# A change to a kernel

A Trainium2 kernel in raw Bass. Each change is traced through the code before it is run; then its result is given, and at the end why.

## The inputs

From the reference program:

~~~python
D_MODEL = 1024
BATCH = 1
SEQ = 512
DEPTH = 1
EPS = 1e-6
NEG_INF = -1e30
FORCE_SCORE = 1e4
N_BRANCH = 3
GMLP_WIDTH = 1024
GMLP_GROUPS = 4
GMLP_GROUP_DIM = GMLP_WIDTH // GMLP_GROUPS
GMLP_CHUNK = 128
NSA_HEADS = 16
NSA_KV_GROUPS = 4
NSA_HEAD_DIM = 64
NSA_HPG = NSA_HEADS // NSA_KV_GROUPS
NSA_Q_WIDTH = NSA_HEADS * NSA_HEAD_DIM
NSA_KV_WIDTH = NSA_KV_GROUPS * NSA_HEAD_DIM
CMP_BLOCK = 32
CMP_STRIDE = 16
CMP_HIDDEN = 256
SEL_BLOCK = 64
SEL_TOP_N = 16
WINDOW = 512
NSA_Q_CHUNK = 64
RNN_WIDTH = 1024
RNN_HEADS = 16
RNN_HEAD_DIM = RNN_WIDTH // RNN_HEADS
CONV_WIDTH = 4
LRU_C = 8.0
D_FF = -(-8 * D_MODEL // (3 * 256)) * 256
IN_SPLITS = (GMLP_WIDTH, GMLP_WIDTH, NSA_Q_WIDTH, 6 * NSA_KV_WIDTH, N_BRANCH * NSA_HEADS, RNN_WIDTH, RNN_WIDTH, N_BRANCH * D_MODEL)
D_IN = sum(IN_SPLITS)
DEPTH_2 = 2
ATT_PATTERNS = ((128, 1), (512, 4), (2048, 16))
N_ATT_GROUPS = 3
ATT_HEADS_PER_GROUP = 4
ATT_HEAD_DIM = 128
ATT_OUT = ATT_HEADS_PER_GROUP * ATT_HEAD_DIM
def setup_inputs(seed=0):
    out = dict(first_inputs(seed))
    for name, value in second_inputs(seed + 1).items():
        if name != "x":
            out[name + "_2"] = value
    return out
def setup_inputs(seed=0):
    import zlib
    import numpy as np
    out = dict(_drawn_inputs(seed))
    spreads = {}
    factors = {'gmlp_ln_g': 2.895,
     'gmlp_ln_b': 3.111,
     'nsa_pe_k': 8.0,
     'rnn_ba': 6.623,
     'rnn_bx': 4.555,
     'norm_w_2': 8.0,
     'b_ada_2': 8.0,
     'ret_gn_w_2': 8.0,
     'final_norm_w_2': 5.71}
    for name, (base, spread) in spreads.items():
        noise = np.random.default_rng([zlib.crc32(name.encode()), seed]).standard_normal(out[name].shape)
        drawn = base * np.exp(spread * noise) if base else spread * noise
        out[name] = __import__('jax').numpy.asarray(drawn.astype(out[name].dtype))
    for name, factor in factors.items():
        out[name] = (out[name] * factor).astype(out[name].dtype)
    return out
~~~

## The kernel

This version passes the check below. Parts that the changes do not touch are left out, as marked.

~~~python
import numpy as np
import concourse.bass as bass
from concourse import mybir
from contextlib import ExitStack
S = 512
D = 1024
KT = D // 128
TT = S // 128
D_FF = 2816
FT = D_FF // 128
EPS = 1e-6
NEG = -1e30
# ... lines 13 to 27 left out
R0 = 72
# ... lines 29 to 34 left out
        self.sem, self.step, self.n, self.at = sem, step, 0, {}
    def __call__(self, *key):
        return self.named(key)
    def named(self, *keys):
        self.n += self.step
        for key in keys:
            assert self.at.setdefault(key, self.n) == self.n, key
        return self.sem, self.step
    def by(self, *key):
        return self, self.at.get(key, 0) if Signal.counting else self.at[key]
    def now(self):
        return self, self.n
class Counted:
    def then_inc(self, sem, step):
        return self
    def wait_ge(self, sem, value):
        pass
# ... lines 52 to 64 left out
def f(ap):
    return ap.bitcast(F32)
# ... lines 67 to 93 left out
    def __init__(self, name, sqs, acc, before=None, by="dve"):
        self.name, self.sqs, self.acc, self.before, self.by = name, sqs, acc, before, by
# ... lines 96 to 108 left out
def program(nc, A, out):
# ... lines 110 to 117 left out
    def at(name, kb, shape, dt=F32):
        return nc.alloc_sbuf_tensor_at(name, shape, dt, offset=base + int(round(kb * 1024)))
    banks = [ctx.enter_context(nc.psum_tensor(f"bank{i}", [128, 512], F32)) for i in range(8)]
# ... lines 121 to 138 left out
    sq = [at(f"sq{i}", R0 + 64 + 2 * i, [128, 512]) for i in range(6)]
    ht = by_half(*(at(f"ht{i}", R0 + 104 + 2 * i, [128, 512]) for i in range(4)))
    w1 = [at(f"w1{x}", R0 + 16 * i, [128, 16, 256]) for i, x in enumerate("kv")]
    E = [at(f"E{x}", R0 + 32 + 4 * i, [128, 4, 256]) for i, x in enumerate("kv")]
    blk = [at(f"blk{x}", R0 + 40 + 8 * i, [128, 16, 4, 32]) for i, x in enumerate("kv")]
# ... lines 144 to 150 stand in the diff
    RG = at("RG", R0 + 80, [128, KT, 512])
    xs = [(at(f"xs_hi{i}", o, [128, 512], F32R), at(f"xs_lo{i}", o + 2, [128, 512], F32R))
          for i, o in enumerate((R0 + 80, R0 + 84, R0 + 88))]
    Yhi = at("Yhi", R0, [128, KT, 512], F32R)
    Ylo = at("Ylo", R0 + 16, [128, KT, 512], F32R)
    KS = [[at(f"KS{g}{odd}", R0 + 32 + 8 * g + 4 * odd, [128, 2, 512], F32R) for odd in range(2)] for g in range(2)]
    VS = [at(f"VS{g}", R0 + 48 + 8 * g, [128, TT, 2, 2, 128], F32R) for g in range(2)]
    U = at("U", R0 + 64, [128, KT, 512])
    VT = at("VT", R0 + 96, [128, TT, D])
    wst = at("wst", R0 + 128, [128, 4, 128])
    bs = at("bs", R0 + 130, [128, 4, 128])
    rw = at("rw", R0 + 132, [128, 4, 128])
    keep = at("keep", R0 + 135, [128, 128])
    mix = [at(f"mix{i}", R0 + 112 + 2 * i, [128, TT, 128]) for i in range(2)]
    mt = [at(f"mt{i}", R0 + 116 + .5 * i, [128, 128]) for i in range(2)]
# ... lines 166 to 180 stand in the diff
    tmp = at("tmp", R0 + 132, [128, 512])
    MShi = at("MShi", R0 + 32, [128, KT, 512], F32R)
    MSlo = at("MSlo", R0 + 48, [128, KT, 512], F32R)
    mod = at("mod", 5, [128, 2, 24])
# ... lines 185 to 214 left out
    PB = [at(f"PB{i}", R0 + 80 + 7.5 * i, [128, 1920]) for i in range(2)]
# ... lines 216 to 264 left out
    norm_sums, cmp_sums, gmlp_sums = signal("norm_sums"), signal("cmp_sums"), signal("gmlp_sums")
    cmp_scored, scored, turned_, valued = signal("cmp_scored"), signal("scored"), signal("turned"), signal("valued")
# ... lines 267 to 269 left out
    act_norm, act_soft, act_cmp, act_rnn = signal("act_norm"), signal("act_soft"), signal("act_cmp"), signal("act_rnn")
    act_kqv, act_rg, act_gmlp, act_nsa = signal("act_kqv"), signal("act_rg"), signal("act_gmlp"), signal("act_nsa")
    act_merge, act_mod, act_o, act_ffn = signal("act_merge"), signal("act_mod"), signal("act_o"), signal("act_ffn")
    act_rot, act_att, act_ret, act_proj = signal("act_rot"), signal("act_att"), signal("act_ret"), signal("act_proj")
    ready0, dve_norm, dve_soft, dve_cmp = signal("ready0"), signal("dve_norm"), signal("dve_soft"), signal("dve_cmp")
    dve_rnn, dve_kqv, dve_rg, dve_gmlp = signal("dve_rnn"), signal("dve_kqv"), signal("dve_rg"), signal("dve_gmlp")
    dve_nsa, dve_merge, dve_mod, dve_o = signal("dve_nsa"), signal("dve_merge"), signal("dve_mod"), signal("dve_o")
# ... lines 277 to 279 left out
    pool_norm, pool_nsa, pool_att, pool_ret = signal("pool_norm"), signal("pool_nsa"), signal("pool_att"), signal("pool_ret")
    class Order:
        def __init__(self, e):
            self.e, self.passed = e, {}
        def wait_ge(self, *points):
            for s, value in flat(points):
                if self.passed.get(s, 0) < value:
                    self.e.wait_ge(s.sem, value)
                    self.passed[s] = value
# ... lines 289 to 342 left out
        def tile(self, calm=False):
# ... lines 344 to 353 left out
            first = k - k % self.parts[s]
# ... lines 355 to 400 left out
        def product_t(self, X, key, width, spots, evac, tokens=lambda x, t: x[:, 128 * t:128 * t + 128]):
# ... lines 402 to 425 left out
        def halves(self, parts, before=None, after=None, deep=1, early=2):
# ... lines 427 to 499 left out
        def normed(self, c, N, x_ready, hs, scale, shift, H_free, *before, by=None, gap=0):
            gone = [None] * len(hs)
            h = c.start // 256
            def rest(k, odd):
# ... lines 504 to 626 left out
        def evac_k(self, gp, br):
            def evac(o, done, c):
                self.keys_high(gp, br, o, done)
                def low():
                    self.keys_low(gp, br, o)
                    yield 1
# ... lines 633 to 706 left out
        def two(self, u):
            gp, i, pp, odd = SUBS[u]
            if self.q_there[4 * gp + 2 * pp + 1] and u not in self.twos:
# ... lines 710 to 717 left out
        def low(self, key, b, src, hi, lo, *points):
            def high():
                self.high_part(key, src, hi, points)
                self.soon.append([2, rest])
            def rest():
                self.low_part(key, src, hi, lo)
                self.split_there.add(key)
                self.freed[b] = [dve_nsa.by("low", *key)]
                self.spots.append(b)
            self.soon.append([1, high])
        def cmp_scores(self, gp, i):
# ... lines 729 to 735 left out
            self.freed[b] = [dve_nsa.by("cmp sum", gp, i)]
            self.spots.append(b)
            yield 1
            self.cmp_weights(gp, i)
        def cmp_turned(self, gp, i, pp):
# ... lines 741 to 747 stand in the diff
            self.two(u)
            if u + 1 < len(SUBS):
                self.two(u + 1)
            had, last = [], []
            def least():
                b, n = had.pop(0)
                self.least(u, n, b)
                self.freed[b] = [dve_nsa.by("least", u, n)]
# ... lines 756 to 773 left out
        def turned(self, u, s):
# ... lines 775 to 777 left out
            self.low(("pt", u, s), b, banks[b][:, :].rearrange("p (b n) -> p b n", b=2), pt_hi[k][:, :, :], pt_lo[k][:, :, :],
                     turned_.by("pt", u, s), self.pt_free[k], self.spare_free)
            return u, s, k
        def valued_(self, u, s, k):
            gp, i, pp, odd = SUBS[u]
# ... lines 783 to 786 left out
            ob = self.o_at
            self.times(u, s, k, ob, self.freed[ob])
            self.pt_free[k] = valued.by("pt", u, s)
            if s < i:
                return
            v, j = 2 * (4 * gp + i) + pp, 4 * gp + 2 * pp
            while ("ct", v) not in self.split_there:
# ... lines 794 to 1084 left out
        def walk(self):
# ... lines 1086 to 1144 left out
            for u in range(len(SUBS) + 2):
# ... lines 1146 to 1150 left out
                if u < len(SUBS):
                    gp, i, pp, odd = SUBS[u]
# ... lines 1153 to 1260 left out
        def rotations(self, norm_done):
# ... lines 1262 to 1264 left out
            for i, (period, bits, count) in enumerate(((8192 * np.pi, 6, 9), (2 * np.pi, 10, 5), (2 * np.pi, 10, 5))):
                self.angle_turns(i, period)
                rest = period
# ... lines 1268 to 1372 left out
    SUBS = [(gp, i, pp, odd) for gp in range(2) for i in range(TT) for pp in range(2) for odd in range(2)]
# ... lines 1374 to 1376 left out
    START = [sum(WIDTH[:n]) for n in range(8)]
# ... lines 1378 to 1441 left out
    class Pe(Order):
        def mm(self, o, lhs, rhs, start, stop):
            return self.e.matmul(o, lhs, rhs, start=start, stop=stop)
# ... lines 1445 to 1472 left out
        def row_sums(self, N, h, o, parts, bank_free):
# ... lines 1474 to 1478 left out
            ins.then_inc(*norm_sums("rows", N.name, h))
        def row_spread(self, N, h, o, root, bank_free):
            self.wait_ge(dve_norm.by("inverse", N.name, h), ident_in.by(0), bank_free)
            self.mm(o[:, 0:128], root[:, 0:1].broadcast_to([128, 128]), ident[:, :], True, True)
            self.mm(o[:, 128:256], root[:, 1:2].broadcast_to([128, 128]), ident[:, :], True, True).then_inc(
                *norm_sums("spread", N.name, h))
        def cmp_hidden(self, x, n, j, b, bank_free):
            self.wait_ge(dve_cmp.by("block", x, 15), w1_in[x].by(0), bank_free)
            ins = self.mm(banks[b][:, 0:128], w1[x][:, j, 128 * n:128 * n + 128], blk[x][:, j, :, :], j == 0, j == 15)
            if j == 15:
                ins.then_inc(*cmp_sums("hid", x, n))
        def cmp_keys(self, b, bank_free):
            self.wait_ge(act_cmp.by("hid", 0, 1), w2_in[0].by(0), bank_free)
            self.mm(banks[b][0:64, 0:128], w2[0][:, 0, :], hid[0][:, 0, :], True, False)
            self.mm(banks[b][0:64, 0:128], w2[0][:, 1, :], hid[0][:, 1, :], False, True).then_inc(*cmp_sums("key"))
        def cmp_values(self, b, bank_free):
            self.wait_ge(act_cmp.by("hid", 1, 1), w2_in[1].by(0), bank_free)
            for g in range(4):
                for n in range(2):
                    ins = self.mm(banks[b][0:32, 64 * g:64 * g + 64], hid[1][:, n, 32 * g:32 * g + 32], w2[1][:, n, :], n == 0, n == 1)
            ins.then_inc(*cmp_sums("value"))
# ... lines 1500 to 1503 left out
        def mix_sums(self, b, bank_free):
            self.wait_ge(dve_gmlp.by("causal", 3), ready0.by("ones"), bank_free)
            for g in range(4):
                ins = self.mm(banks[b][:, 128 * g:128 * g + 128], ones[:, :], wst[:, g, :], True, True)
            ins.then_inc(*gmlp_sums("rows"))
        def mix_chunks(self, n, b, bank_free):
            for t in range(TT):
                self.wait_ge(dve_gmlp.by("normed", t), bank_free)
                ins = self.mm(banks[b][:, 128 * t:128 * t + 128], VT[:, t, 128 * n:128 * n + 128], wst[:, n // 2, :], True, True)
            ins.then_inc(*gmlp_sums("mixed", n))
        def cmp_qk(self, gp, i, h, b, bank_free):
            q = (slice(0, 128), 4 * gp + h, slice(128 * i, 128 * i + 128))
            self.wait_ge(act_kqv.by("q", 4 * gp + h), dve_kqv.by("q", 4 * gp + h), dve_cmp.by("key", 3), bank_free)
            self.mm(banks[b][:, 128 * h:128 * h + 128], Yhi[q], kc[:, gp, :], True, False)
            ins = self.mm(banks[b][:, 128 * h:128 * h + 64], Ylo[q], kc[:, gp, 0:64], False, True)
            if h == 3:
                ins.then_inc(*cmp_scored(gp, i))
        def cmp_turn(self, gp, i, pp, b, bank_free):
            n = 4 * gp + i
            self.wait_ge(pool_nsa.by("cmp", gp, i), bank_free, ident_in.by(0))
            for h in range(2):
                ins = self.transpose(banks[b][0:64, 128 * h:128 * h + 128], C1[n % 2][:, 64 * (2 * pp + h):64 * (2 * pp + h) + 64])
# ... lines 1526 to 1538 stand in the diff
                for h in range(2):
                    ins = self.transpose(banks[b][:, 256 * br + 128 * h:256 * br + 128 * h + 128], PP[u % 3][:, h, br, 128 * s:128 * s + 128])
            ins.then_inc(*turned_("pt", u, s))
        def times(self, u, s, k, ob, bank_free):
            gp, i, pp, odd = SUBS[u]
            o = banks[ob][:, 0:256]
            self.wait_ge(act_nsa.by("high", "pt", u, s), dve_kqv.by("v", gp, 3), bank_free)
            for br in range(2):
                self.mm(o, VS[gp][:, s, br, odd, :], pt_hi[k][:, br, :], s == 0 and br == 0, False)
                self.wait_ge(dve_nsa.by("low", "pt", u, s))
                ins = self.mm(o, VS[gp][:, s, br, odd, :], pt_lo[k][:, br, :], False, False)
# ... lines 1550 to 1561 stand in the diff
                ins = self.transpose(banks[b][:, 128 * s:128 * s + 128], vfB[i][:, 128 * s:128 * s + 128])
            ins.then_inc(*att_turned("v", L, hh))
        def att_qk(self, L, hh, n, b, first, final, bank_free):
            q, k, x = qB[hh % 2][0], kB[hh % 2][0], slice(128 * n, 128 * n + 128)
            half_ = 0 if hh else 256
            self.wait_ge(act_att.by("q", L, hh, 0, half_), dve_att.by("q", L, hh, 0, half_), dve_att.by("k", L, hh, 0, half_), bank_free)
            if n == 0:
                o = banks[b][:, 0:256].rearrange("p (s n) -> p s n", s=2)
                self.mm(o, q[0][:, x], k[:, :, x], True, False)
                ins = self.mm(o[:, 0, :], q[1][:, x], k[:, 0, x], False, False)
            else:
                keys, col = slice(128 * n - 128, 128 * n + 128), 0 if first else 256
                ins = self.mm3(banks[b][:, col:col + 256], (q[0][:, x], q[1][:, x]), (k[:, 0, keys], k[:, 1, keys]), first, final)
            if final:
                ins.then_inc(*att_scored(L, hh, n))
        def att_qk_dilated(self, L, hh, n, b, bank_free):
            x = slice(128 * (n - 4), 128 * (n - 4) + 128)
            for g in (1, 2):
# ... lines 1580 to 1583 left out
                self.mm(o, q[0][:, x], k[:, :, x], g == 1, False)
                ins = self.mm(o[:, 0, :], q[1][:, x], k[:, 0, x], False, g == 2)
# ... lines 1586 to 1595 left out
        def att_times_near(self, L, hh, x, k, ob, bank_free):
            i2, c = hh % 2, 0
            self.wait_ge(act_att.by("t", L, hh, x), dve_att.by("v0", L, hh), bank_free, dve_att.by("t", L, hh, x))
            for g, s, have in PACKS[x]:
                n, y = 128 * len(have), have[0][1]
                ins = self.mm3(banks[ob][:, 128 * y:128 * y + n], (vB[i2][0][:, s, :], vB[i2][1][:, s, :]),
# ... lines 1602 to 1604 left out
        def att_times_dilated(self, L, hh, x, k, ob, bank_free):
# ... lines 1606 to 1634 left out
    class Act(Order):
        def put(self, o, a, func=ACT.Copy, **kw):
            return self.e.activation(o, a, func, **kw)
# ... lines 1638 to 1643 left out
        def square(self, q, x, key, scale, by, points):
            if by is None:
                self.wait_ge(*points)
                self.put(q, x, ACT.Square, scale=scale).then_inc(*act_norm("square", *key))
        def root(self, N, h, o, small_, free):
            self.wait_ge(norm_sums.by("rows", N.name, h), ready0.by("eps"), free)
            self.put(small_, o, ACT.Sqrt, scale=1. / D, bias=eps[:, :]).then_inc(*act_norm("root", N.name, h))
        def h_rounded(self, N, k, c, t, shift, points):
            h = c.start // 256
            self.wait_ge(dve_norm.by("scaled", N.name, k, h), *points)
            if shift is None:
                self.put(Hhi[:, k, c], t).then_inc(*act_norm("h", N.name, k, h))
            else:
                self.put(Hhi[:, k, c], t, ACT.Identity, scale=1.0, bias=shift).then_inc(*act_norm("h", N.name, k, h))
        def h_rest(self, N, k, c, t, shift, odd, who):
            h = c.start // 256
            if odd and shift is not None:
                self.wait_ge(act_norm.by("h", N.name, k, h))
                self.put(t, t, ACT.Identity, scale=1.0, bias=shift).then_inc(*act_norm("shifted", N.name, k, h))
# ... lines 1663 to 1665 left out
        def cmp_gelu(self, x, n, b):
            self.wait_ge(cmp_sums.by("hid", x, n))
# ... lines 1668 to 1673 left out
        def gate_tanh(self, j, what, o):
            self.wait_ge(sums.by("gate", j, what), ready0.by("half"), act_norm.by("h", "first", KT - 1, 1),
                         pool_norm.by("rest", "first", KT - 1, 1))
# ... lines 1677 to 1690 left out
        def keys_high(self, gp, br, o, done):
            self.wait_ge(done, dve_cmp.by("value", 3), sums.by("gate", (5, 6)[br] if gp == 0 else 7, 1))
            for odd in range(2):
                self.put(KS[gp][odd][ROWS[odd], br, :], o[ROWS[odd], :]).then_inc(*act_kqv("k", gp, br, odd))
        def query_split(self, j, o, done):
            self.wait_ge(done, dve_cmp.by("value", 3))
            self.put(Yhi[:, j, :], o).then_inc(*act_kqv("q", j))
        def value_split(self, gp, t, n, b, done):
            v = VS[gp][:, t + 1 - n:t + 1, :, :, :].rearrange("p t b o n -> p (t b o) n")
            self.wait_ge(done, dve_cmp.by("value", 3), sums.by("gate", 7, 1))
            self.put(v[:, :, 0:64], banks[b][:, 0:256 * n].rearrange("p (x n) -> p x n", n=64)).then_inc(*act_kqv("v", gp, t))
        def branch_gate(self, t, b):
            self.wait_ge(dve_kqv.by("v", 0, t), act_kqv.by("v", 0, t))
            self.put(gate[:, t, :], banks[b][:, 256:304], ACT.Tanh, scale=.5).then_inc(*act_kqv("gate", t))
        def rg_gate(self, j, o, done):
            self.wait_ge(done, dve_cmp.by("value", 3))
# ... lines 1707 to 1713 left out
        def mix_rows(self, b):
            self.wait_ge(gmlp_sums.by("rows"), sums.by("gate", 7, 1))
            self.put(rw[:, :, :].rearrange("p g t -> p (g t)"), banks[b][:, :]).then_inc(*act_gmlp("rows"))
        def mix_norm(self):
            self.wait_ge(dve_gmlp.by("aggr", TT - 1))
            self.put(rstd, aggr[:, :, 1], ACT.Sqrt, scale=1.0, bias=eps[:, :]).then_inc(*act_gmlp("root"))
# ... lines 1720 to 1729 stand in the diff
            self.wait_ge(dve_nsa.by("cmp less", gp, i))
            self.put(c, c, ACT.Exp, scale=.125).then_inc(*act_nsa("cmp exp", gp, i))
        def exps(self, u, n):
            slot, width = u % 3, 128 * (SUBS[u][1] + 1)
            mn, l, r = sub(u)
            dst = PP[slot][:, n // 2, n % 2, 0:width]
            self.wait_ge(dve_nsa.by("least", u, n))
            self.put(dst, dst, ACT.Exp, scale=-1., bias=mn[:, n:n + 1], accum_out=l[:, n:n + 1]).then_inc(*act_nsa("exp", u, n))
        def high_part(self, key, src, hi, points):
            self.wait_ge(*points, dve_gmlp.by("ya", KT - 1), dve_rg.by("yc", KT - 1))
            self.put(hi, src).then_inc(*act_nsa("high", *key))
        def out_high(self, u, v, ob, free, spare_free):
            gp, i, pp, odd = SUBS[u]
            o = banks[ob][:, 0:256].rearrange("p (h t) -> p h t", h=2)
            self.wait_ge(valued.by("out", u), free, spare_free)
            self.put(ov[v % 2][64 * odd:64 * odd + 64, :, :], o[64:128]).then_inc(*act_nsa("out", u))
        def out_split(self, u, v):
            gp, i, pp, odd = SUBS[u]
            j = 4 * gp + 2 * pp
            self.wait_ge(dve_nsa.by("out", u))
            self.put(Yhi[:, j:j + 2, 128 * i:128 * i + 128], ov[v % 2][:, :, :]).then_inc(*act_nsa("y", v))
        def merge_gate(self, n, o, done):
            self.wait_ge(done, valued.by("ct", 7))
            self.put(GB[n // 4][:, n % 4, :], o, ACT.Tanh, scale=.5).then_inc(*act_nsa("gb", n))
# ... lines 1754 to 1756 left out
        def merge_y(self, br, n, o, done):
            before = dve_merge.by("part", br, n - 2) if n > 1 else dve_merge.by("part", 0, KT + n - 2) if br else [
                turned_.by("pt", len(SUBS) - 1, 3), self.pt_free, act_nsa.by("y", 15), pool_nsa.by("y", 15)]
            self.wait_ge(done, before)
            self.put(G2[n % 2][:, :], o, ACT.Tanh, scale=.5).then_inc(*act_merge("g", br, n))
        def merge_split(self, br, k, free):
            src, ready = ((U, dve_gmlp.by("ya", k)), (RG, dve_rg.by("yc", k)))[br]
            self.wait_ge(free, ready)
            self.put(Yhi[:, k, :], src[:, k, :]).then_inc(*act_merge("y", br, k))
# ... lines 1766 to 1769 left out
        def o_evac(self, name, dst, n, o, c, g, points):
            self.wait_ge(ready0.by("gh"), *points)
            self.put(dst[:, n, c], o, ACT.Copy, scale=gh[:, g + n:g + n + 1]).then_inc(*act_o(name, n, c.start))
# ... lines 1773 to 1816 left out
        def silu2(self, key, dst, o, points):
            self.wait_ge(*points)
            self.put(dst, o, ACT.Tanh, scale=.5).then_inc(*act_att(*key))
# ... lines 1820 to 1864 left out
    class Dve(Order):
        def tt(self, o, a, b, op):
            return self.e.tensor_tensor(o, a, b, op)
# ... lines 1868 to 1887 left out
        def inverse(self, N, h, small_):
            self.wait_ge(act_norm.by("root", N.name, h))
# ... lines 1890 to 1893 left out
        def h_rest(self, N, k, c, t, shift, odd, who):
# ... lines 1895 to 1897 left out
            self.wait_ge(act_norm.by("h", N.name, k, h))
            if shift is not None:
                self.stt(Hlo[:, k, c], t, shift, f(Hhi[:, k, c]), ALU.add, ALU.subtract).then_inc(*dve_norm("rest", N.name, k, h))
            else:
                self.tt(Hlo[:, k, c], t, f(Hhi[:, k, c]), ALU.subtract).then_inc(*dve_norm("rest", N.name, k, h))
# ... lines 1903 to 1938 left out
            self.ts(coefh[:, :], c6, 2., None, ALU.mult).then_inc(*dve_soft("coefh"))
        def cmp_pairs(self, x, i, o, done, c):
            self.wait_ge(done)
            for odd in range(2):
                for g in range(2):
# ... lines 1944 to 1949 stand in the diff
                self.e.memset(blk[x][:, :, :, 31:32], 0.0)
            self.wait_ge(dve_cmp.by("pairs", x, 1, 256))
            self.ts(blk[x][:, j, :, 0:31], E[x][:, :, j:j + 241:8], P(("pe_k", "pe_v")[x], j), None, ALU.add).then_inc(*dve_cmp("block", x, j))
        def cmp_keys(self, b, bank_free):
            self.wait_ge(cmp_sums.by("key"), dve_cmp.by("zero"))
            for g in range(4):
                dst = kc[64 * (g % 2):64 * (g % 2) + 64, g // 2, :].rearrange("p (s a n) -> p s a n", s=2, a=2)[:, :, g % 2, :]
                o = banks[b][0:64, 32 * g:32 * g + 32]
                self.e.tensor_copy(dst[:, 0, :], o).then_inc(*dve_cmp("key high", g))
# ... lines 1959 to 1970 stand in the diff
            self.ts(x, o, P("conv_w", 24 + j), P("conv_b", j), ALU.mult, ALU.add).then_inc(*dve_rnn("conv", j, 0))
            for d in range(1, 4):
                self.wait_ge(dve_rnn.by("conv", j, d - 1))
                self.stt(x[:, d:512], o[:, 0:512 - d], P("conv_w", 8 * (3 - d) + j), x[:, d:512], ALU.mult, ALU.add).then_inc(
                    *dve_rnn("conv", j, d))
            h, l = xs[j % 3]
            self.wait_ge(act_rnn.by("xs", j))
            self.tt(l[:, :], x, f(h[:, :]), ALU.subtract).then_inc(*dve_rnn("xs", j))
# ... lines 1979 to 1981 left out
        def rec_gain(self, j):
# ... lines 1983 to 1986 left out
            self.stt(x, x, 2., x, ALU.subtract, ALU.mult).then_inc(*dve_rnn("square", j))
# ... lines 1988 to 1993 left out
        def keys_low(self, gp, br, o):
            self.wait_ge(act_kqv.by("k", gp, br, 1), sums.by("gate", (5, 6)[br] if gp == 0 else 7, 1))
            for odd in range(2):
                ins = self.tt(KS[gp][odd][ROWS[1 - odd], br, :], o[ROWS[odd], :], f(KS[gp][odd][ROWS[odd], br, :]), ALU.subtract)
            ins.then_inc(*dve_kqv("k", gp, br))
        def query_split(self, j, o, done):
            self.wait_ge(act_kqv.by("q", j))
            self.tt(Ylo[:, j, :], o, f(Yhi[:, j, :]), ALU.subtract).then_inc(*dve_kqv("q", j))
        def value_split(self, gp, t, n, b, done):
            v = VS[gp][:, t + 1 - n:t + 1, :, :, :].rearrange("p t b o n -> p (t b o) n")
            self.wait_ge(act_kqv.by("v", gp, t))
            self.tt(v[:, :, 64:128], banks[b][:, 0:256 * n].rearrange("p (x n) -> p x n", n=64), f(v[:, :, 0:64]), ALU.subtract).then_inc(
                *dve_kqv("v", gp, t))
        def branch_gates_end(self):
            self.wait_ge(act_kqv.by("gate", TT - 1))
            self.ts(gate[:, :, :], gate[:, :, :], .5, .5, ALU.mult, ALU.add).then_inc(*dve_kqv("gates"))
# ... lines 2010 to 2023 left out
        def mix_norm(self):
# ... lines 2025 to 2027 left out
            for t in range(TT):
                self.ts(VT[:, t, :], VT[:, t, :], aggr[:, t, 0:1], rstd[:, t:t + 1], ALU.subtract, ALU.mult).then_inc(*dve_gmlp("normed", t))
        def mix_bias(self, n):
            self.wait_ge(act_gmlp.by("rows"), bs_in.by(0), dve_gmlp.by("ya", n - 2) if n > 1 else None)
# ... lines 2032 to 2039 left out
        def cmp_softmax(self, gp, i, b):
# ... lines 2041 to 2045 left out
            self.wait_ge(cmp_scored.by(gp, i), cmask_in.by(0), turned_.by("ct", 2 * (n - 2) + 1) if n > 1 else None)
            self.tt(c4, o[:, :, 0, :, :], mask.rearrange("p (h a) n -> p h a n", a=2), ALU.add).then_inc(*dve_nsa("cmp masked", gp, i))
            self.wait_ge(dve_nsa.now())
            self.tt(c4, c4, o[:, :, 1, :, :], ALU.add).then_inc(*dve_nsa("cmp sum", gp, i))
            self.wait_ge(dve_nsa.now())
            self.e.tensor_reduce(mx, c, AX.X, ALU.max).then_inc(*dve_nsa("cmp most", gp, i))
            self.wait_ge(dve_nsa.now())
            self.tt(c, c, mx.unsqueeze(2).broadcast_to([128, 8, 32]), ALU.subtract).then_inc(*dve_nsa("cmp less", gp, i))
        def cmp_weights(self, gp, i):
# ... lines 2055 to 2057 left out
            self.wait_ge(act_nsa.by("cmp exp", gp, i))
            self.e.tensor_reduce(l, c, AX.X, ALU.add).then_inc(*dve_nsa("cmp total", gp, i))
            self.wait_ge(dve_nsa.now())
            self.e.reciprocal(r, l).then_inc(*dve_nsa("cmp inverse", gp, i))
            self.wait_ge(dve_nsa.now(), dve_kqv.by("gates"))
            g = gate[:, i, 24 * gp:24 * gp + 24].rearrange("p (a h b) -> p h a b", a=2, b=3)[:, :, :, 0]
            ins = self.tt(r2, r2, g, ALU.mult)
            if i == 0:
                ins.then_inc(*dve_nsa("cmp gated", gp, i))
                self.wait_ge(dve_nsa.now(), some_in.by(0))
                ins = self.ts(r, r, some[:, 0:1], None, ALU.mult)
            ins.then_inc(*dve_nsa("cmp weight", gp, i))
        def least(self, u, n, b):
            slot, width = u % 3, 128 * (SUBS[u][1] + 1)
            mn, l, r = sub(u)
            self.wait_ge(scored.by(u, n), tri_in.by(0), turned_.by("pt", u - 3, SUBS[u - 3][1]) if u > 2 else None)
            self.e.tensor_tensor_reduce(PP[slot][:, n // 2, n % 2, 0:width], banks[b][:, 0:width], tri[:, 512 - width:512], -.125, 3e38,
                                        ALU.add, ALU.min, mn[:, n:n + 1]).then_inc(*dve_nsa("least", u, n))
        def weights(self, u):
            gp, i, pp, odd = SUBS[u]
# ... lines 2078 to 2080 left out
            self.wait_ge(act_nsa.by("exp", u, 3))
            self.e.reciprocal(r, l).then_inc(*dve_nsa("inverse", u))
            self.wait_ge(dve_nsa.now(), dve_kqv.by("gates"))
            self.tt(r2, r2, w, ALU.mult).then_inc(*dve_nsa("weight", u))
        def low_part(self, key, src, hi, lo):
            self.wait_ge(act_nsa.by("high", *key))
            self.tt(lo, src, f(hi), ALU.subtract).then_inc(*dve_nsa("low", *key))
        def out_add(self, u, v, ob):
            odd = SUBS[u][3]
            t, o = ov[v % 2][64 * odd:64 * odd + 64, :, :], banks[ob][:, 0:256].rearrange("p (h t) -> p h t", h=2)
            self.wait_ge(act_nsa.by("out", u))
            self.tt(t, t, o[0:64], ALU.add).then_inc(*dve_nsa("out", u))
# ... lines 2093 to 2106 left out
        def merge_b(self, n, o, done):
            self.wait_ge(done, act_nsa.by("gb", n))
            self.stt(M[:, n, :], GB[n // 4][:, n % 4, :], 1., o, ALU.add, ALU.mult).then_inc(*dve_merge("b", n))
        def merge_split(self, br, k, free):
            src = (U, RG)[br]
            self.wait_ge(act_merge.by("y", br, k))
            self.tt(Ylo[:, k, :], src[:, k, :], f(Yhi[:, k, :]), ALU.subtract).then_inc(*dve_merge("y", br, k))
        def merge_branch(self, br, n, o, done):
# ... lines 2115 to 2121 left out
            if br:
                self.wait_ge(act_merge.by("m", n))
                self.tt(MSlo[:, n, :], M[:, n, :], f(MShi[:, n, :]), ALU.subtract).then_inc(*dve_merge("m", n))
        def o_times(self, name, dst, k, c, N1, points):
            self.wait_ge(*points)
            self.tt(dst[:, k, c], dst[:, k, c], N1.r, ALU.mult).then_inc(*dve_o("times", name, k, c.start // 256))
        def x_add(self, name, dst, k, c, points):
            h = c.start // 256
            self.wait_ge(dve_o.by("times", name, k, h), *points)
            self.tt(XR[:, k, c], XR[:, k, c], dst[:, k, c], ALU.add).then_inc(*dve_o("x", name, k, h))
        def first_gated(self, i):
# ... lines 2133 to 2137 left out
            self.tt(Flo[:, i, :], f2[i][:, :], f(Fhi[:, i, :]), ALU.subtract).then_inc(*dve_ffn("f", i))
# ... lines 2139 to 2142 left out
        def ffn_up(self, n, o, done, norm_done):
# ... lines 2144 to 2147 left out
            self.tt(Flo[:, n, :], f2[i][:, :], f(Fhi[:, n, :]), ALU.subtract).then_inc(*dve_ffn("f", n))
# ... lines 2149 to 2185 left out
        def rows_split(self, key, t, hi, lo, b, points):
            self.wait_ge(act_att.by(*key, t))
            self.tt(lo, banks[b][:, :].rearrange("p (t g n) -> p t g n", t=2, g=2), f(hi), ALU.subtract).then_inc(*dve_att(*key, t))
        def v_turn(self, L, hh, i, b, bank_free, points):
            hi, lo = vB[hh % 2]
            self.wait_ge(act_att.by("v0", L, hh))
            self.tt(lo[:, :, :], banks[b][:, :].rearrange("p (s n) -> p s n", s=TT), f(hi[:, :, :]), ALU.subtract).then_inc(*dve_att("v0", L, hh))
        def silu2(self, key, dst, o, points):
            self.wait_ge(act_att.by(*key))
            self.stt(dst, dst, 1., o, ALU.add, ALU.mult).then_inc(*dve_att(*key))
        def att_least(self, L, hh, n, b, first, p_free):
            i2, w = hh % 2, WIDTH[n]
            dst, mk, a = PB[i2][:, START[n]:START[n] + w], mB[:, START[n]:START[n] + w], stat[i2][:, n:n + 1]
            col = 0 if first else 256
            self.wait_ge(att_scored.by(L, hh, n | 1 if n < 4 else n), dilated_in.by(L), p_free)
            if n == 0 or n > 3:
                c1 = 128 if n == 0 else 256
                self.tt(dst, banks[b][:, c1:c1 + w], mk, ALU.add).then_inc(*dve_att("masked", L, hh, n))
# ... lines 2204 to 2268 left out
        def ret_decay(self, L, r, mb, b, af_free, a_free):
# ... lines 2270 to 2273 left out
            self.tt(aB[mb][1][:, 0:n], a[:, 0:n], f(aB[mb][0][:, 0:n]), ALU.subtract).then_inc(*dve_ret("a", L, r, mb))
# ... lines 2275 to 2280 left out
        def ret_aggr(self, L, r):
# ... lines 2282 to 2290 left out
            for t in range(TT):
                self.ts(oB[:, t, :], oB[:, t, :], ag[:, t, 0:1], rs[:, t:t + 1], ALU.subtract, ALU.mult).then_inc(*dve_ret("normed", L, r, t))
# ... lines 2293 to 2299 left out
        def proj_ret(self, L, n, o, done, W_free):
# ... lines 2301 to 2305 left out
            self.tt(WSlo[n], MB[n][:, :], f(WShi[n]), ALU.subtract).then_inc(*dve_proj("w", L, n))
        def att_split(self, L, k, free):
            self.wait_ge(act_proj.by("ya", L, k))
            self.tt(YSlo[:, k, :], YAT[:, k, :], f(YShi[:, k, :]), ALU.subtract).then_inc(*dve_proj("ya", L, k))
        def ret_split(self, L, k, free):
            self.wait_ge(act_proj.by("yr", L, k))
            self.tt(RSlo[:, k, :], ZR[k][:, :], f(RShi[:, k, :]), ALU.subtract).then_inc(*dve_proj("yr", L, k))
# ... lines 2313 to 2318 left out
    class Pool(Order):
        def rest_weights(self, s, x, k, n):
            self.wait_ge(w_rounded.by(s, k))
            self.e.tensor_tensor(x.lo[:, k:k + n, :], x.raw[:, k:k + n, :], f(x.hi[:, k:k + n, :]), ALU.subtract).then_inc(*w_rest(s, k))
        def add_square(self, N, acc, q, key, points):
            if N.by == "pool":
                self.wait_ge(*points)
                self.e.tensor_tensor(acc, acc, q, ALU.add).then_inc(*pool_norm("add", *key))
        def h_rest(self, N, k, c, t, shift, odd, who):
            h = c.start // 256
            if who == "pool":
                self.wait_ge(act_norm.by("shifted" if shift is not None else "h", N.name, k, h))
                self.e.tensor_tensor(Hlo[:, k, c], t, f(Hhi[:, k, c]), ALU.subtract).then_inc(*pool_norm("rest", N.name, k, h))
        def cmp_weights(self, gp, i):
            n = 4 * gp + i
            c, r = C1[n % 2][:, :].rearrange("p (h n) -> p h n", h=8), small[:, 64 + 24 * (n % 2):72 + 24 * (n % 2)]
            self.wait_ge(dve_nsa.by("cmp weight", gp, i))
            self.e.tensor_tensor(c, c, r.unsqueeze(2).broadcast_to([128, 8, 32]), ALU.mult).then_inc(*pool_nsa("cmp", gp, i))
        def weights(self, u):
            mn, l, r = sub(u)
            width = 128 * (SUBS[u][1] + 1)
            self.wait_ge(dve_nsa.by("weight", u))
# ... lines 2341 to 2343 left out
        def out_split(self, u, v):
            gp, i, pp, odd = SUBS[u]
            j = 4 * gp + 2 * pp
            y = (slice(0, 128), slice(j, j + 2), slice(128 * i, 128 * i + 128))
            self.wait_ge(act_nsa.by("y", v))
            self.e.tensor_tensor(Ylo[y], ov[v % 2][:, :, :], f(Yhi[y]), ALU.subtract).then_inc(*pool_nsa("y", v))
# ... lines 2350 to 2356 left out
        def rotate_second(self, L, r, what, i, j, o, points):
            a, b_ = rot[0:2] if what == "q" else rot[2:4]
            self.wait_ge(dve_ret.by("sine", L, r, what))
            self.e.tensor_tensor(a[:, :], a[:, :], vfB[i][:, :], ALU.subtract).then_inc(*pool_ret("turned", L, r, what, 0))
# ... lines 2361 to 2403 left out
def layout(i):
    w = i["w_in"][0]
    at = np.cumsum([0, 1024, 1024, 1024] + [256] * 6 + [48, 1024, 1024, 3072]).tolist()
    u, v, q, kc, vc, ks, vs, kw, vw, ng, xr, rg, mg = (w[:, a:b] for a, b in zip(at, at[1:]))
# ... lines 2408 to 2424 left out
    br = {x: i["w_br_" + x][0] for x in "abc"}
# ... lines 2426 to 2437 left out
        at = np.cumsum([0, 1536, 1536, 1536, 512] + [1024] * 6).tolist()
# ... lines 2439 to 2495 left out
        "bs": np.ascontiguousarray(i["gmlp_bs"][0].reshape(1, 512)),
    }
def kernel(**inputs):
    import numpy as _np
# ... lines 2500 to 2506 stand in the diff
        args[name] = nc.dram_tensor(f"in_{name}", a.shape, _mybir.dt.from_np(a.dtype), kind="ExternalInput").ap()
    out = nc.dram_tensor("out", [128, KT, S], F32, kind="ExternalOutput").ap()
    program(nc, args, out)
    r = _run(nc, [arrays], core_ids=[0])
    y = _np.asarray(r.results[0]["out"])
    return _np.ascontiguousarray(y.transpose(1, 0, 2).reshape(D, S).T).reshape(1, S, D)
~~~

## The check

Each version is built for the chip and then run in the instruction-level simulator with its race detector on. The run must end, and the outputs must be finite and agree with the reference within bounds. A version can fail by a data race, a semaphore race, a deadlock, NaN or inf, wrong values, a read of memory that it has not written, or a refusal by the build. The simulator fills memory that was never written with NaN and refuses most reads of bytes that still belong to an earlier tile.

## Change 1, to the kernel above

~~~diff
--- before.py
+++ after.py
@@ -144,7 +144,7 @@
     hid = [at(f"hid{x}", R0 + 56 + i, [128, 2, 128]) for i, x in enumerate("kv")]
     w2 = [at(f"w2{x}", R0 + 58 + .5 * i, [128, 2, 64]) for i, x in enumerate("kv")]
     kc = at("kc", 7, [128, 2, 128], F32R)
-    vc = at("vc", R0 + 134, [64, 2, 128], F32R)
+    vc = at("vc", R0 + 136, [128, 2, 2, 128], F32R)
     XC = at("XC", R0 + 96, [128, KT, 512])
     TR = at("TR", R0 + 64, [128, KT, 512])
     TI = at("TI", R0 + 112, [128, KT, 512])
@@ -166,15 +166,15 @@
     stats = tiny[:, 0:48].rearrange("p (t n) -> p t n", t=TT)
     aggr = tiny[:, 48:56].rearrange("p (t n) -> p t n", t=TT)
     rstd = tiny[:, 56:60]
-    QQ = [at(f"QQ{i}", 32 + i, [128, 2, 128], F32R) for i in range(2)]
+    Y2 = at("Y2", R0, [128, 2, KT, 512], F32R)
+    QQ = [at(f"QQ{i}", 32 + 2 * i, [128, 2, 2, 128], F32R) for i in range(2)]
     small = at("small", 6.28125, [128, 128])
     PP = [at(f"PP{i}", R0 + 96 + 8 * i, [128, 2, 2, 512]) for i in range(3)]
     pt_hi = [at(f"pt_hi{i}", o, [128, 2, 256], F32R) for i, o in enumerate((R0 + 120, R0 + 124, 36))]
     pt_lo = [at(f"pt_lo{i}", o + 2, [128, 2, 256], F32R) for i, o in enumerate((R0 + 120, R0 + 124, 36))]
     C1 = [at(f"C1{i}", R0 + 128 + i, [128, 256]) for i in range(2)]
-    ct_hi = [at(f"ct_hi{i}", R0 + 130 + 2 * i, [64, 256], F32R) for i in range(2)]
-    ct_lo = [at(f"ct_lo{i}", R0 + 131 + 2 * i, [64, 256], F32R) for i in range(2)]
-    ov = [at(f"ov{i}", 34 + i, [128, 2, 128]) for i in range(2)]
+    ct = [at(f"ct{i}", R0 + 130 + i, [128, 256], F32R) for i in range(2)]
+    ov = [at(f"ov{i}", R0 + 132 + i, [128, 2, 128]) for i in range(2)]
     GB = [at(f"GB{i}", R0 + 32 + 16 * i, [128, 4, 512]) for i in range(2)]
     M = at("M", R0 + 96, [128, KT, 512])
     G2 = [at(f"G2{i}", R0 + 128 + 2 * i, [128, 512]) for i in range(2)]
@@ -741,7 +741,7 @@
             b = self.spots.pop(0)
             self.cmp_turn(gp, i, pp, b, self.freed[b])
             v = 2 * (4 * gp + i) + pp
-            self.low(("ct", v), b, banks[b][0:64, 0:256], ct_hi[v % 2][:, :], ct_lo[v % 2][:, :],
+            self.low(("ct", v), b, banks[b][0:64, 0:256], ct[v % 2][0:64, :], ct[v % 2][64:128, :],
                      turned_.by("ct", v), valued.by("ct", v - 2) if v > 1 else None)
         def scores(self, u):
             gp, i, pp, odd = SUBS[u]
@@ -1526,13 +1526,10 @@
             ins.then_inc(*turned_("ct", 2 * n + pp))
         def qk(self, u, n, b, bank_free):
             gp, i, pp, odd = SUBS[u]
-            h, br = n // 2, n % 2
-            width, rows, j = 128 * (i + 1), slice(64 * odd, 64 * odd + 64), 4 * gp + 2 * pp + h
+            h, br, width = n // 2, n % 2, 128 * (i + 1)
             self.wait_ge(act_nsa.by("twice", u), dve_kqv.by("k", gp, br), bank_free)
-            self.mm(banks[b][:, 0:width], QQ[u % 2][:, h, :], KS[gp][odd][:, br, 0:width], True, False)
-            self.wait_ge(dve_kqv.by("q", j))
-            self.mm(banks[b][:, 0:width], Ylo[rows, j, 128 * i:128 * i + 128], KS[gp][odd][rows, br, 0:width], False, True).then_inc(
-                *scored(u, n))
+            self.mm(banks[b][:, 0:width], QQ[u % 2][:, 0, h, :], KS[gp][odd][:, br, 0:width], True, False)
+            self.mm(banks[b][:, 0:width], QQ[u % 2][:, 1, h, :], KS[gp][odd][:, br, 0:width], False, True).then_inc(*scored(u, n))
         def turn(self, u, s, b, bank_free):
             self.wait_ge(pool_nsa.by("p", u, 3), bank_free, ident_in.by(0))
             for br in range(2):
@@ -1550,12 +1547,9 @@
             ins.then_inc(*valued("pt", u, s))
         def cmp_times(self, u, v, ob):
             gp, i, pp, odd = SUBS[u]
-            rows, o = slice(32 * odd, 32 * odd + 32), banks[ob][:, 0:256]
-            self.wait_ge(act_nsa.by("high", "ct", v), dve_cmp.by("value", 3))
-            self.mm(o, vc[rows, gp, :], ct_hi[v % 2][rows, :], False, False)
-            self.wait_ge(dve_nsa.by("low", "ct", v))
             names = [("out", u)] + [("ct", v)] * odd
-            self.mm(o, vc[rows, gp, :], ct_lo[v % 2][rows, :], False, True).then_inc(*valued.named(*names))
+            self.wait_ge(act_nsa.by("high", "ct", v), dve_nsa.by("low", "ct", v), dve_cmp.by("value", 3))
+            self.mm(banks[ob][:, 0:256], vc[:, gp, odd, :], ct[v % 2][:, :], False, True).then_inc(*valued.named(*names))
         def v_turn(self, L, hh, i, b, bank_free, points):
             self.wait_ge(act_att.by("v", L, hh), bank_free)
             for s in range(TT):
@@ -1720,10 +1714,10 @@
         def twice(self, u, spare_free):
             gp, i, pp, odd = SUBS[u]
             j = 4 * gp + 2 * pp
-            src = Yhi[64 * odd:64 * odd + 64, j:j + 2, 128 * i:128 * i + 128]
+            src = Y2[64 * odd:64 * odd + 64, :, j:j + 2, 128 * i:128 * i + 128]
             self.wait_ge(act_kqv.by("q", j + 1), dve_kqv.by("q", j + 1), scored.by(u - 2, 3) if u > 1 else None, spare_free)
             for y in range(2):
-                ins = self.put(QQ[u % 2][64 * y:64 * y + 64, :, :], src)
+                ins = self.put(QQ[u % 2][64 * y:64 * y + 64, :, :, :], src)
             ins.then_inc(*act_nsa("twice", u))
         def cmp_softmax(self, gp, i, b):
             c = C1[(4 * gp + i) % 2][:, :].rearrange("p (h n) -> p h n", h=8)
@@ -1944,6 +1938,7 @@
                     ins = self.e.tensor_copy(E[x][64 * odd:64 * odd + 64, 2 * i + g, c.start // 2:c.stop // 2], o[64 * g:64 * g + 64, odd:256:2])
             ins.then_inc(*dve_cmp("pairs", x, i, c.start))
         def cmp_zero(self):
+            self.e.memset(f(vc[:, :, :, :]), 0.0)
             self.e.memset(f(kc[:, :, :]), 0.0).then_inc(*dve_cmp("zero"))
         def cmp_block(self, x, j):
             if j == 0:
@@ -1959,12 +1954,15 @@
                 self.wait_ge(dve_cmp.now())
                 self.tt(dst[:, 1, :], o, f(dst[:, 0, :]), ALU.subtract).then_inc(*dve_cmp("key", g))
         def cmp_values(self, b, bank_free):
-            self.wait_ge(cmp_sums.by("value"), act_norm.by("h", "first", KT - 1, 1), pool_norm.by("rest", "first", KT - 1, 1))
+            self.wait_ge(cmp_sums.by("value"), dve_cmp.by("zero"), act_norm.by("h", "first", KT - 1, 1), pool_norm.by("rest", "first", KT - 1, 1))
             for g in range(4):
-                dst, o = vc[32 * (g % 2):32 * (g % 2) + 32, g // 2, :], banks[b][0:32, 64 * g:64 * g + 64]
+                a, o = 32 * (g % 2), banks[b][0:32, 64 * g:64 * g + 64]
+                dst = vc[a:a + 32, g // 2, g % 2, :]
                 self.e.tensor_copy(dst[:, 0:64], o).then_inc(*dve_cmp("value high", g))
                 self.wait_ge(dve_cmp.now())
-                self.tt(dst[:, 64:128], o, f(dst[:, 0:64]), ALU.subtract).then_inc(*dve_cmp("value", g))
+                self.tt(dst[:, 64:128], o, f(dst[:, 0:64]), ALU.subtract).then_inc(*dve_cmp("value low", g))
+                self.wait_ge(dve_cmp.now())
+                self.e.tensor_copy(vc[64 + a:96 + a, g // 2, g % 2, :], dst).then_inc(*dve_cmp("value", g))
         def conv(self, j, o, done):
             x = XC[:, j, :]
             self.wait_ge(done)
@@ -2500,7 +2498,7 @@
     import concourse.bacc as _bacc
     from concourse import mybir as _mybir
     from concourse.bass_utils import run_bass_kernel_spmd as _run
-    nc = _bacc.Bacc("TRN2", target_bir_lowering=False, num_devices=1)
+    nc = _bacc.Bacc("TRN2", target_bir_lowering=False, num_devices=1, dynamic_dma_scratch_size=2048)
     arrays, args = {}, {}
     for name, a in layout({k: _np.asarray(v) for k, v in inputs.items()}).items():
         arrays[f"in_{name}"] = a
~~~

### Trace

1. The diff in order.
 - `vc` moves from R0+134 to R0+136 and grows to `[128, 2, 2, 128]` F32R.
 - `Y2` is a new view at R0. `QQ` doubles to 2 KiB each at 32 and 34. `ct_hi`/`ct_lo` become `ct` at R0+130+i on 128 partitions. `ov` moves from 34+i to R0+132+i.
 - `cmp_turned` passes the two halves of `ct`.
 - `qk` takes both operands from `QQ` and loses its `dve_kqv.by("q", j)` wait.
 - `cmp_times` becomes one matmul with all waits in front.
 - `twice` copies high and low from `Y2`.
 - `cmp_zero` also clears `vc`. `cmp_values` waits on "zero", gains key "value low" and a copy into partitions 64 to 127.
 - `dynamic_dma_scratch_size=2048` is new.

2. Space. `vc` holds 2·2·128·4 = 2048 B, so with R0 = 72 it covers base + 212992 to 215040 (208 to 210 KiB). The partition has 224 KiB = 229376 B; the Trainium skill's SBUF page takes a 16 KiB descriptor scratch off it, which leaves 212992. So `vc` would start exactly at the old limit. With 2048 B of scratch, 227328 B are left, 12288 above 215040. `base` is left out, but `keep` already ended at 207.5 KiB above it, so the part of base above the scratch was at most 512 B if the default is the skill's 16 KiB. This fits. Whether Pool issues descriptor-heavy DMAs that need more scratch is in left-out lines.

3. Does `vc` share bytes with anything? `keep` ends at R0+135.5, and the other printed buffers end at or before R0+134. Nothing printed reaches 208 KiB, so the early memset disturbs no neighbour.

4. Memset order. `self.e.memset(f(vc...))` has no increment; the next memset, on `kc`, increments "zero". VectorE is strict FIFO by the Trainium skill's PSUM page, and both memsets run on it, as the two writes of `keys_low` share one increment. `cmp_values` now waits `dve_cmp.by("zero")` before its first write, which covers the write-after-write. Could that wait sit ahead of `cmp_zero` on the same queue? `cmp_keys` already has the same wait; the order of calls in `walk` is left out, so this stays a small residue.

5. `cmp_values` by hand. g=0: a=0, writes `vc[0:32, 0, 0]`, then the copy goes to `vc[64:96, 0, 0]`. g=1: a=32, `vc[32:64, 0, 1]` to `vc[96:128, 0, 1]`. g=3: `vc[32:64, 1, 1]` to `vc[96:128, 1, 1]`. The copy reads all 128 columns of dst, columns 64 to 127 having just been written; `self.wait_ge(dve_cmp.now())` after "value low" orders that. The final copy carries ("value", g), so readers on `dve_cmp.by("value", 3)` see all of it. Keys are distinct and the counts are derived, so no constant goes stale. The copy is SBUF to SBUF from quadrant 0 or 1 to 2 or 3 with 32 partitions; `cmp_pairs` and `keys_low` already shift partitions on this engine.

6. `cmp_times` arithmetic. The lhs `vc[:, gp, odd, :]` is 128x128, nonzero in rows 32·odd..+32 and 64+32·odd..+32; the rhs is `ct`, rows 0 to 63 high and 64 to 127 low. The sum is v·high + v·low over the same 32 rows as the two removed matmuls, into the same 128 partitions and 256 columns, with start False and stop True. Do the zero rows meet unwritten memory? `vc` is cleared everywhere; `ct` rows 0:64 come from `high_part` and 64:128 from `low_part`, and both are waited for. No NaN gets in.

7. `low_part` for `ct`: `tt(lo, src, f(hi))` has a PSUM input at partition 0, an SBUF input at partition 0 and an output at 64. One PSUM input and one SBUF input are legal. Reuse: `valued.by("ct", v - 2)` is waited for in `high_part`, and `low_part` follows `act_nsa.by("high", ...)`. That value rides on the odd matmul, the later of two readers on PE, where matmuls complete in program order. Sound.

8. Is the combined wait in front of `cmp_times` a cycle? `while ("ct", v) not in self.split_there` holds until `rest` has issued the low part, and the old second matmul needed the same value. Nothing new hangs on it.

9. `Y2`. Yhi is 8·512·4 = 16 KiB at R0 and Ylo is at R0+16, so `Y2[:, 0]` is Yhi and `Y2[:, 1]` is Ylo. `twice` reads `[64, 2, 2, 128]`, three free dimensions on each side. Ylo is ready through `dve_kqv.by("q", j + 1)`, which was already there; j precedes it on DVE. For u=0: rows 0:64, j=0,1, i=0. For u=31: rows 64:128, j=6,7, i=3.

10. Write-after-read on Ylo: Pool's `out_split` writes it after `act_nsa.by("y", v)`. `twice` for both odd values stands earlier on the ScalarE FIFO, because the out results need their scores. That increment closes it.

11. `qk`: both matmuls wait on "twice". The first gives q_high·(k_high + k_low), the second now q_low·(k_high + k_low) instead of q_low·k_high, which adds a tiny correct term. Reuse of `QQ` is held by `scored.by(u - 2, 3)`. The removed wait covered only PE's own Ylo read; `cmp_qk` keeps its own.

12. `QQ[1]` takes 34 to 36, formerly `ov`. `twice` has `spare_free`, the same point that guarded old `ov`. A later writer there that followed the old ov reads also follows the last scores.

13. `ov` takes R0+132..134, over `rw` and `tmp`. Old `ct_hi[1]` and `ct_lo[1]` lay there. `out_high` is behind `valued.by("out", u)`, itself behind a `high_part` that waited for `dve_gmlp.by("ya", KT - 1)`, so `rw` readers are finished. Afterwards, could `tmp` overwrite `ov` before Pool reads it? The lines using `tmp` are left out; the printed `merge_y` waits on `act_nsa.by("y", 15), pool_nsa.by("y", 15)`, the last readers of `ov`, before any merge gate. `G2[1]` over `ct` has that guard too.

14. No printed line shows a fault. The riskiest new access is ScalarE's read of Ylo through `Y2`, closed by `dve_kqv.by("q", j + 1)` before it and `act_nsa.by("y", v)` after it. The residue is the smaller DMA scratch, and `tmp` in unseen lines. The forecast is a pass.

Verdict before the run: it passes the check (chance of passing: 85 in 100).

### Result

The version read memory that it had not written, or went out of bounds.

~~~text
RuntimeError: Attempt to read data for sbuf tensor Y2_117 (id: 74) accessed memory that's potentially conflicting with
  - Yhi_99 (line 119, 
~~~

## Trying a fix

The message refuses a read through `Y2_117`, id 74, because the bytes potentially conflict with `Yhi_99`, named with line 119; the rest is cut. Only `twice` reads `Y2` in the printed lines. Its bytes, from R0 to R0+32, are right, but they are written as `Yhi` and `Ylo`, two other allocations: `query_split` on ScalarE and on VectorE fills them, and nothing writes through `Y2`. Step 9 proved equal addresses and order, not one owner. The allocation `Y2 = at("Y2", ...)` together with the source in `twice` set this off. A repair has to read each half through the tensor that wrote it and still fill both halves of `QQ`. Making `Yhi` and `Ylo` slices of one tensor would serve too, but would touch every user, unseen ones included. `ct`, `vc` and `QQ` are written and read under their own names.

~~~diff
--- before.py
+++ after.py
@@ -167,5 +167,4 @@
     aggr = tiny[:, 48:56].rearrange("p (t n) -> p t n", t=TT)
     rstd = tiny[:, 56:60]
-    Y2 = at("Y2", R0, [128, 2, KT, 512], F32R)
     QQ = [at(f"QQ{i}", 32 + 2 * i, [128, 2, 2, 128], F32R) for i in range(2)]
     small = at("small", 6.28125, [128, 128])
@@ -1715,8 +1714,9 @@
             gp, i, pp, odd = SUBS[u]
             j = 4 * gp + 2 * pp
-            src = Y2[64 * odd:64 * odd + 64, :, j:j + 2, 128 * i:128 * i + 128]
+            src = (slice(64 * odd, 64 * odd + 64), slice(j, j + 2), slice(128 * i, 128 * i + 128))
             self.wait_ge(act_kqv.by("q", j + 1), dve_kqv.by("q", j + 1), scored.by(u - 2, 3) if u > 1 else None, spare_free)
             for y in range(2):
-                ins = self.put(QQ[u % 2][64 * y:64 * y + 64, :, :, :], src)
+                for part, Y in enumerate((Yhi, Ylo)):
+                    ins = self.put(QQ[u % 2][64 * y:64 * y + 64, part, :, :], Y[src])
             ins.then_inc(*act_nsa("twice", u))
         def cmp_softmax(self, gp, i, b):
~~~

Four copies now fill each `QQ` from `Yhi` and `Ylo` under the names that wrote them, so the alias is gone. The last copy alone increments, as before, on the same in-order engine, and no count changes. `dve_kqv.by("q", j + 1)` covers the reads of `Ylo`, and `act_nsa.by("y", v)` precedes Pool's overwrite. What could still show is a fault behind the first: the moved `ov`, the wider `QQ`, or the smaller scratch against left-out lines. A pass is likely. Chance of passing: 85 in 100.

The patched version passed the check.

The run bears out that the read through `Y2` was the refused access. It did not test the separate hunks alone, and the patched version was not run on a chip. The patch only quiets the check: `QQ` receives the same values in the same order. It gives up the joint copy, so `twice` issues four copies in place of two. The sentence that slices of one tensor "would touch every user" is false: slices bound to the names `Yhi` and `Ylo` leave the printed users' lines as they stand.

## Why change 1 failed

The deciding rule, stated with the check, refuses most reads of bytes that still belong to an earlier tile. Before the change `twice` read `Yhi` and the second matmul of `qk` read `Ylo`, each under the name that `query_split` had written.

For a chip the repair only satisfies the check: the offset is explicit, and `twice` waits for `act_kqv.by("q", j + 1)` and `dve_kqv.by("q", j + 1)`, so the read would find the right bytes.

The trace in hindsight. Step 9 took equal addresses for one tensor, on step 1's wording that `Y2` "is a new view at R0". The printed `at` returns `nc.alloc_sbuf_tensor_at(...)`, an allocation, whereas real views in the same code are slices, such as `stats = tiny[:, 0:48].rearrange(...)`. Asking which printed line writes under the name `Y2` before `twice` gives none.

Step 14 named this very access as the riskiest and closed it with `dve_kqv.by("q", j + 1)`, which orders the data but does not change the owner of the bytes. So its "No printed line shows a fault" was false: the printed `at`, the allocation of `Y2` and the read in `twice` show it.

The recounts of steps 2, 3, 12 and 13 hold. The two doubts that step 14 left open, the smaller DMA scratch and `tmp` over `ov`, stand unchanged in the patched version, and no fault came of them there.

To carry over. When a change adds a second fixed-address allocation over live buffers in order to read them together, check that those bytes are written under the new name before the read. Matching addresses and correct waits do not satisfy this simulator; reading each part through the allocation that wrote it does.
